# A change to a kernel

A Trainium2 kernel in raw Bass. Each change is traced through the code before it is run; then its result is given, and at the end why.

## The inputs

From the reference program:

~~~python
D_MODEL = 1024
BATCH = 1
SEQ = 256
DEPTH = 2
HEAD_DIM = 64
N_Q_HEADS = 8
N_KV_HEADS = 2
GQA_GROUP = N_Q_HEADS // N_KV_HEADS
ATTN_WIDTH = N_Q_HEADS * HEAD_DIM
KV_WIDTH = N_KV_HEADS * HEAD_DIM
QKV_COLS = ATTN_WIDTH + 2 * KV_WIDTH
CONV_WIDTH = D_MODEL - ATTN_WIDTH
IN_COLS = QKV_COLS + 3 * CONV_WIDTH
D_FF = 2752
BLOCK = 128
WINDOW = 128
N_BUCKETS = 32
MAX_DISTANCE = 128
GRID_W = 64
ROPE_THETA = 10000.0
SHORT_K = 3
HYENA_EMB = 33
HYENA_FILTER_WIDTH = 64
HYENA_MIN_DECAY = math.log(1e-2) / 0.3
HYENA_MAX_DECAY = math.log(1e-2) / 1.5
EPS = 1e-6
NEG_INF = -1e30
N_EVEN = (DEPTH + 1) // 2
N_ODD = DEPTH // 2
DA_HEADS = 4
DA_HEAD_DIM = 64
DA_WIDTH = DA_HEADS * 2 * DA_HEAD_DIM
CONV_CH = 512
CONV_WIDTH_2 = 31
SB_HEADS = 8
SB_HEAD_DIM = 64
SB_WIDTH = SB_HEADS * SB_HEAD_DIM
N_BRANCH = 3
Q_BLOCK = 128
MAX_POS_OFFSET = 1024
NEG_INF_2 = -1e30
IN_SIZES = (DA_WIDTH, DA_WIDTH, DA_WIDTH, 2 * CONV_CH, SB_WIDTH, SB_WIDTH, SB_WIDTH, N_BRANCH * D_MODEL)
def setup_inputs(seed=0):
    out = dict(first_inputs(seed))
    for name, value in second_inputs(seed + 1).items():
        if name != "x":
            out[name + "_2"] = value
    return out
def setup_inputs(seed=0):
    import zlib
    import numpy as np
    out = dict(_drawn_inputs(seed))
    spreads = {}
    factors = {'a_qk_g': 8.0,
     'a_sink': 8.0,
     'b_conv_b': 5.237,
     'c_qk_g': 8.0,
     'd_conv_b': 2.849,
     'd_f_b1': 3.05,
     'd_f_b2': 3.098,
     'd_f_b3': 3.26,
     'd_f_freq': 4.104,
     'norm_mix_g_2': 6.403,
     'qn_g_2': 8.0,
     'kn_g_2': 8.0,
     'lam_q1_2': 5.177,
     'lam_k1_2': 7.996,
     'lam_q2_2': 4.604,
     'lam_k2_2': 8.0,
     'subln_g_2': 6.625,
     'b_dw_2': 5.596,
     'conv_ln_g_2': 8.0,
     'conv_ln_b_2': 8.0,
     'b_proj_b_2': 6.734}
    for name, (base, spread) in spreads.items():
        noise = np.random.default_rng([zlib.crc32(name.encode()), seed]).standard_normal(out[name].shape)
        drawn = base * np.exp(spread * noise) if base else spread * noise
        out[name] = __import__('jax').numpy.asarray(drawn.astype(out[name].dtype))
    for name, factor in factors.items():
        out[name] = (out[name] * factor).astype(out[name].dtype)
    return out
~~~

## The kernel

This version passes the check below. Parts that the changes do not touch are left out, as marked.

~~~python
from contextlib import ExitStack
import math
import numpy as np
import concourse.bass as bass
from concourse import mybir
F32 = mybir.dt.float32
F32R = mybir.dt.float32r
I32 = mybir.dt.int32
ACT = mybir.ActivationFunctionType
ALU = mybir.AluOpType
AX = mybir.AxisListType.X
P = 128
D = 1024
KD = D // P
T = 256
TB = T // P
DEPTH = 2
# ... lines 18 to 20 left out
N_EXPERTS = 64
# ... lines 22 to 39 left out
WIDE_FROM, NARROW_FROM = 15, 31
WIDE, NARROW = 128, 64
assert TOP * T // (WIDE_FROM + 1) <= WIDE and TOP * T // (NARROW_FROM + 1) <= NARROW
GATHERED = N_EXPERTS - WIDE_FROM
BATCHES = [range(i, min(i + 4, GATHERED)) for i in range(0, GATHERED, 4)]
LISTED = {(2 + i // 2, i % 2): range(2 * i, min(2 * i + 2, len(BATCHES))) for i in range((len(BATCHES) + 1) // 2)}
def routed_order():
    gathered = []
    for i in range(NARROW_FROM - WIDE_FROM):
        gathered += [("wide", WIDE_FROM + i), ("narrow", NARROW_FROM + 2 * i), ("narrow", NARROW_FROM + 2 * i + 1)]
    gathered.append(("narrow", N_EXPERTS - 1))
# ... lines 51 to 57 left out
ORDER = routed_order()
def nth(layer, i, total):
    return 16 * (layer * ((total + 1 - i % 2) // 2) + i // 2 + 1)
def gathers(n):
# ... lines 62 to 68 stand in the diff
    [("norm_mix_g_2", 16), ("norm_ffn_g_2", 16), ("b_dw_2", 8), ("conv_ln_g_2", 8), ("conv_ln_b_2", 8),
     ("b_proj_b_2", 16), ("subln_g_2", 2), ("a_qk_g", 2), ("c_qk_g", 2), ("qn_g_2", 2), ("kn_g_2", 2)],
    [("w_dw_2.0", 124)],
# ... lines 72 to 84 left out
MATS = ["ident", "flip", "ones", "heads", "axial", "rotate", "later", "all_later"]
def constants():
    f = np.float32
    i = np.arange(P)
    mats = {
        "ident": np.eye(P),
# ... lines 91 to 119 left out
    both = np.repeat(ang.T, 2, axis=0)
    both = np.concatenate([both, both], axis=0)
# ... lines 122 to 126 left out
    before = (k[:, None] < q[None, :]).astype(float).reshape(TB, P, T).transpose(1, 0, 2)
# ... lines 128 to 172 left out
def build(nc, A, out):
    ctx = ExitStack()
    with ctx:
# ... lines 176 to 179 left out
        def rounded(name, shape, over, at=0):
            return nc.alloc_sbuf_tensor_at(name, shape, F32R, offset=place[over] + 4 * at)
        def sem(name):
            return ctx.enter_context(nc.semaphore(name))
# ... lines 184 to 186 left out
        work = sb("work", [P, 78, T])
# ... lines 188 to 190 left out
        pT = sb("pT", [P, 2, TB, T])
        sq = pb[:, :, :, :].rearrange("p a b t -> p (a b) t")
        silu = pb[:, 0]
        hid = rounded("hid", [P, 2, T], "pb", 2 * T)
        gated = pT[:, 1]
        rt = pb[:, 2:4, :, :].rearrange("p a b t -> p (a b t)")[:, 0:12 * N_EXPERTS].rearrange("p (n e) -> p n e", e=N_EXPERTS)
# ... lines 197 to 204 left out
        std = sb("std", [P, T])
        rstd = sb("rstd", [P, T])
        wr = sb("wr", [P, KD, N_EXPERTS])
        br = sb("br", [P, DEPTH, N_EXPERTS])
# ... lines 209 to 212 left out
        slot_tok = sb("slot_tok", [P, GATHERED], I32)
        slot_gate = sb("slot_gate", [P, GATHERED])
        expert_at = sb("expert_at", [P, N_EXPERTS], I32)
        bank = [ctx.enter_context(nc.psum_tensor(f"bank{i}", [P, 512], F32)) for i in range(8)]
        M = {n: mats[:, i, :] for i, n in enumerate(MATS)}
        iota, earlier, fold = sort[:, 0:P], sort[:, P:2 * P], sort[:, 2 * P:2 * P + NARROW]
        own = sort[:, 2 * P + NARROW:2 * P + NARROW + 1]
        tok_ids = sort[:, 2 * P + NARROW + 1:2 * P + NARROW + 3]
        own_few = sort[:, 2 * P + NARROW + 3:2 * P + NARROW + 4]
# ... lines 222 to 226 left out
        lam = columns(DEPTH)
        lsum = columns(2 * DEPTH)
# ... lines 229 to 231 left out
        subg = columns(DEPTH)
# ... lines 233 to 237 left out
        def tiles(a, n):
            return work[:, a:a + n, :]
# ... lines 240 to 249 left out
        pos_i = work[:, TRIG + 1, :].bitcast(I32)
        hi = rounded("hi", [P, 6, KD * P], "work")
        hh = rounded("hh", [P, KD, T], "work", 24 * T)
        h_lo = rounded("h_lo", [P, KD, T], "h")
        ring_lo = rounded("ring_lo", [P, RING, SLAB], "ring")
# ... lines 255 to 257 left out
        hid_lo = rounded("hid_lo", [P, 2, T], "work", 70 * T)
        assert place["vp"] == place["kz"] + 4 * 8 * T and place["macc"] == place["wmod"] + 4 * 2 * D
        far_up = nc.alloc_sbuf_tensor_at("far_up", [P, 2, SLAB], F32, offset=place["kz"])
        far_up_lo = rounded("far_up_lo", [P, 2, SLAB], "kz")
        far_down = tiles(48, 8).rearrange("p a t -> p (a t)")
        far_down_lo = rounded("far_down_lo", [P, SLAB], "work", 48 * T)
        hi_far = rounded("hi_far", [P, 4, KD * P], "work", 32 * T)
        rows = tiles(56, 8).rearrange("p a t -> p (a t)").rearrange("p (b d) -> p b d", b=TB)
        og = rounded("og", [P, 2, D], "work", 56 * T)
        tok_gate = rounded("tok_gate", [P, TB, GATHERED, 4], "axial")
        got = nc.alloc_sbuf_tensor_at("got", [P, 2, D], F32, offset=place["wmod"])
        hg = rounded("hg", [P, 2, KD * P], "macc")
        pre = nc.alloc_sbuf_tensor_at("pre", [P, 2 * T], F32, offset=place["macc"] + 4 * 2 * D)
        hidden_few = nc.alloc_sbuf_tensor_at("hidden_few", [P, T], F32, offset=place["macc"] + 4 * (2 * D + 2 * T))
# ... lines 272 to 278 stand in the diff
            return tiles(a, 8).rearrange("p a t -> p (a t)").rearrange("p (r c) -> p r c", c=CW)
        ztok = tiles(SQ1, 4).rearrange("p a t -> p (a t)").rearrange("p (b c) -> p b c", b=TB)
        prod = four(6)
        def softplus(i):
            return tiles(RS2 + 4 + 2 * (i % 2), 2)
        def va(b, i):
            return work[:, 8 + 2 * (i // 2) + b, (i % 2) * P:(i % 2 + 1) * P]
        pb_flat = pb[:, :, :, :].rearrange("p a b t -> p (a b t)")
        pT_flat = pT[:, :, :, :].rearrange("p a b t -> p (a b t)")
        def pb_rows(g):
            return pb_flat[:, g * P:(g + 1) * P]
        lam_rows = tiles(MASKS, 2).rearrange("p a t -> p (a t)").rearrange("p (l v d) -> p l v d", l=DEPTH, v=4)
        lam_prod = work[:, MASKS + 2, :].rearrange("p (n d) -> p n d", d=HEAD)
# ... lines 292 to 296 left out
        fw4 = tiles(68, 4).rearrange("p a t -> p (a t)")[0:64, :]
        fh = [h[0:64, 5 + n, :] for n in range(3)]
        froot, frecip = (tiles(n, 2).rearrange("p a t -> p (a t)") for n in (0, 2))
# ... lines 300 to 306 stand in the diff
            sem(n) for n in ("up_done", "silu_done", "gated_done", "hid_done", "down_done"))
        hi_done, lo_done, hid_parts, h_split = (sem(n) for n in ("hi_done", "lo_done", "hid_parts", "h_split"))
        x_done = sem("x_done")
        sums_done = sem("sums_done")
        mod_full = [sem(f"mod_full{i}") for i in range(2)]
        mod_step, mod_summed = sem("mod_step"), sem("mod_summed")
        first_mod = sem("first_mod")
        first_gate, gate_scaled = sem("first_gate"), sem("gate_scaled")
        sq_done, ms_done, std_done, rstd_done, scaled_done, h_ready = (
            sem(n) for n in ("sq_done", "ms_done", "std_done", "rstd_done", "scaled_done", "h_ready"))
        proj_done, proj_taken = sem("proj_done"), sem("proj_taken")
        dve_step, act_step = sem("dve_step"), sem("act_step")
        cond_in, spectrum_in, table_done = (sem(n) for n in ("cond_in", "spectrum_in", "table_done"))
        consts_in, vecs_in, x_in, filter_in, masks_in, router_in, gates_out, window_out, bias_in = (
# ... lines 321 to 330 stand in the diff
        out_half, og_hi_done, og_done, spread_done, scattered = (
            sem(n) for n in ("out_half", "og_hi_done", "og_done", "spread_done", "scattered"))
        turned, columns_done, cond_done, zeroed = (sem(n) for n in ("turned", "columns_done", "cond_done", "zeroed"))
        f_mm, f_arg, f_sin, f_dec, f_sq, f_std, f_norm, f_kf = (
            sem(n) for n in ("f_mm", "f_arg", "f_sin", "f_dec", "f_sq", "f_std", "f_norm", "f_kf"))
        lam_exp = sem("lam_exp")
        red_done, trig_done, gates_turned = sem("red_done"), sem("trig_done"), sem("gates_turned")
        out_turned, out_copied, out_stored = (sem(n) for n in ("out_turned", "out_copied", "out_stored"))
# ... lines 339 to 349 left out
        for s in range(SECTIONS):
# ... lines 351 to 366 left out
            elif kind == "moe":
                n = len(ORDER)
# ... lines 369 to 374 left out
                for u, (what, _) in enumerate(ORDER):
# ... lines 376 to 455 left out
        AB = dict(sq=2, ms=3, std=3, qn=5, kz=1, s_done=8, mx_done=8, p_done=16, pn_done=16, t_done=8, pT_done=8,
                  pv_done=8, o_taken=4, conv=4, es=8)
        CD = dict(sq=2, ms=3, std=3, qn=5, rot=3, kz=1, s_done=8, mx_done=8, p_done=16, pn_done=16, t_done=8, pT_done=8,
                  pv_done=8, o_taken=4, conv=4, z=1, zt=2, ztok=2, uf=4, prod=4, y=4)
        MIX2 = dict(sq=2, ms=4, std=4, qn=8, rot=4, kz=2, dw=4, tap=TAPS * CT - CT, mean=1, csub=4, csq=1, var=1, lnd=5, lnx=4,
                    s_done=8, mx_done=8, p_done=16, pn_done=8, t_done=4, pT_done=4, pv_done=12, o_taken=8, osq=1,
                    oms=2, ostd=2, suba=4, zs=8, sp=8, pre=24, suf=8, arg=8, aexp=8, fin=8, gsig=1, merged=1)
        ROUTE = dict(hh=KD, logits=1, sig=1, rows=1, taken=4, chosen=1, gt=1, sorted=1, ranked=1, masked=1, counted=1, placed=1,
                     turned=1, copied=1, picks=2 * len(BATCHES), summed=len(BATCHES), slots=1)
        class Signals:
            def __init__(self, prefix, totals):
                self.totals = totals
                self.sems = {n: sem(prefix + n) for n in {n: 0 for stage in totals for n in stage}}
# ... lines 469 to 493 left out
        def _(sp):
# ... lines 495 to 499 left out
            def small_loads():
# ... lines 501 to 517 left out
                sp.dma_start(sink, A["a_sink"][0].partition_broadcast(P)).then_inc(masks_in, 16)
                sp.dma_start(invf, A["k_inv"]).then_inc(masks_in, 16)
                sp.dma_start(tie[:, :], A["k_tie"]).then_inc(masks_in, 16)
                sp.dma_start(sort[:, :], A["k_sort"]).then_inc(sort_in, 16)
                sp.dma_start(pos_i, A["positions_2"][0].partition_broadcast(P)).then_inc(masks_in, 16)
                for l in range(DEPTH):
                    sp.dma_start(br[:, l, :], A["b_router_2"][l].partition_broadcast(P)).then_inc(masks_in, 16)
                    for v, name in enumerate(("lam_q1_2", "lam_k1_2", "lam_q2_2", "lam_k2_2")):
                        sp.dma_start(lam_rows[:, l, v, :], A[name][l].partition_broadcast(P)).then_inc(masks_in, 16)
# ... lines 527 to 594 left out
        def _(pool):
# ... lines 596 to 608 left out
            def routed_layer(l):
                pool.wait_ge(rows_in, 32 * (l + 1))
                pool.wait_ge(*XS[7 + 2 * l]("slots", 1))
                for n, (what, rank) in enumerate(ORDER):
# ... lines 613 to 615 left out
                    if p >= 2:
                        pool.wait_ge(turned_in, 2 * (GATHERED * l + p - 1))
                    pool.indirect_dma_start(got[0:m, p % 2, :], None, rows_dram[l].ap(),
                                            bass.IndirectOffsetOnAxis(slot_tok[0:m, rank - WIDE_FROM:rank - WIDE_FROM + 1], 0)).then_inc(got_in[p % 2], 16)
            def clear_keys():
                pool.wait_ge(down_done, plan[8]["tile0"])
                pool.memset(kz[:, :, :], 0.0).then_inc(kz_cleared, 1)
                pool.memset(vp[:, :, :], 0.0).then_inc(kz_cleared, 1)
            pool.wait_ge(zeroed, 5)
            for l in range(DEPTH):
                pool.dma_start(rows_dram[l].ap()[0:1, :], kz[0:1, 0:4, :].rearrange("p a t -> p (a t)")).then_inc(zero_row_in, 16)
            pool.wait_ge(zero_row_in, 16 * DEPTH)
# ... lines 628 to 642 left out
        def _(pe):
# ... lines 644 to 719 left out
            def first_up(sec, m):
                slots, counts = [q[0] for q in sec["slabs"][0]], first_counts(sec)
# ... lines 722 to 868 left out
                        ins = pe.transpose(bank[4 + b][:, t * P:(t + 1) * P], tiles(U_CD, 12)[:, 4 + t, b * P:(b + 1) * P], M["ident"])
# ... lines 870 to 882 left out
            def mixer2(sec, X):
# ... lines 884 to 919 left out
                for i in range(4):
# ... lines 921 to 928 left out
                    for b in range(TB):
                        ins = pe.matmul(bank[3][:, 0:T], va(b, i), pT[:, i % 2, b, :], start=(b == 0), stop=(b == TB - 1))
# ... lines 931 to 933 left out
                pairs(M["ones"], tiles(SQ2, 4), 4, X["oms"], 0)
# ... lines 935 to 946 left out
                for i in range(8):
# ... lines 948 to 951 left out
                    pe.matmul(bank[2][:, 0:T], M["later"], m[:, 0, :], start=True, stop=False)
                    pe.matmul(bank[2][:, 0:T], M["all_later"], m[:, 1, :], start=False, stop=True)
                    pe.matmul(bank[2][:, T:2 * T], M["later"], m[:, 1, :], start=True, stop=True).then_inc(X["suf"], 1)
# ... lines 955 to 961 left out
                    for b in range(TB):
                        ins = pe.matmul(bank[3][:, 0:T], vp[:, 8 * b + i, :], pT[:, i % 2, b, :], start=(i % 2 == 0 and b == 0), stop=(i % 2 == 1 and b == TB - 1))
# ... lines 964 to 982 left out
            def router(sec, X):
                s, l = sec["s"], (sec["s"] - 6) // 2
                pe.wait_ge(router_in, 16 * (l + 1))
                for k in range(KD):
                    pe.wait_ge(h_ready, 8 * s + k + 1)
                    for b in range(TB):
                        ins = pe.matmul(bank[2][:, b * N_EXPERTS:(b + 1) * N_EXPERTS], h[:, k, b * P:(b + 1) * P], wr[:, k, :],
# ... lines 990 to 992 left out
                    for b in range(TB):
                        ins = pe.transpose(bank[4 + 2 * b + k // 4][:, (k % 4) * P:(k % 4 + 1) * P], h[:, k, b * P:(b + 1) * P], M["ident"])
                ins.then_inc(X["rows"], 1)
            def turn_gates(X):
                pe.wait_ge(*X("chosen", 1))
                for b in range(TB):
                    pe.transpose(bank[3][0:N_EXPERTS, b * P:(b + 1) * P], rt[:, 8 + b, :], M["ident"])
                for b in range(TB):
                    pe.matmul(bank[3][:, 2 * P:2 * P + N_EXPERTS], M["ones"], rt[:, 4 + b, :], start=(b == 0), stop=(b == TB - 1))
                for b in range(TB):
                    ins = pe.matmul(bank[3][0:N_EXPERTS, 3 * P:3 * P + 1], rt[:, 4 + b, :], M["ones"][:, 0:1], start=(b == 0), stop=(b == TB - 1))
                ins.then_inc(X["gt"], 1)
            def rank_gates(X):
                pe.wait_ge(*X("sorted", 1))
                gates_t, perm = pT_flat[0:N_EXPERTS, 0:T], rt[0:N_EXPERTS, 10, :]
                pe.matmul(bank[2][0:1, 3 * P:3 * P + N_EXPERTS], own[0:N_EXPERTS, :], perm, start=True, stop=True)
                pe.matmul(bank[2][0:WIDE_FROM, P:P + T], perm[:, 0:WIDE_FROM], gates_t, start=True, stop=True)
                for b in range(TB):
                    ins = pe.matmul(bank[2][:, b * N_EXPERTS:(b + 1) * N_EXPERTS], gates_t[:, b * P:(b + 1) * P], perm, start=True, stop=True)
                ins.then_inc(X["ranked"], 1)
            def count_places(X):
                pe.wait_ge(*X("masked", 1))
                pe.matmul(bank[3][:, 0:N_EXPERTS], earlier, rt[:, 0, :], start=True, stop=True)
                pe.matmul(bank[3][:, N_EXPERTS:2 * N_EXPERTS], earlier, rt[:, 1, :], start=True, stop=False)
                pe.matmul(bank[3][:, N_EXPERTS:2 * N_EXPERTS], M["ones"], rt[:, 0, :], start=False, stop=True).then_inc(X["counted"], 1)
            def turn_places(X):
                pe.wait_ge(*X("placed", 1))
                for b in range(TB):
                    ins = pe.transpose(bank[2][0:N_EXPERTS, b * P:(b + 1) * P], rt[:, 2 + b, :], M["ident"])
# ... lines 1022 to 1029 left out
            def routed(sec, X):
                s, l, t0, split = sec["s"], (sec["s"] - 6) // 2, sec["tile0"], sec["split"]
                last = len(ORDER) - 1
                g0 = GATHERED * l
                def turn_rows(n, ended):
                    if not gathers(n + 1):
                        return
                    p, m = GATHER_NO[n + 1], slots(n + 1)
                    if p == 0:
                        pe.wait_ge(*X("slots", 1))
                    pe.wait_ge(got_in[p % 2], nth(l, p, GATHERED))
                    if g0 + ended:
                        pe.wait_ge(og_done, 2 * (g0 + ended))
                    if p:
                        pe.wait_ge(hg_done, 2 * (g0 + p))
                    for k in range(KD):
                        ins = pe.transpose(bank[2 + k // 4][:, (k % 4) * m:(k % 4 + 1) * m], got[0:m, p % 2, k * P:(k + 1) * P], M["ident"][0:m, 0:m])
                        if k % 4 == 3:
                            ins.then_inc(turned_in, 1)
                def up_few(n):
                    p, wide = GATHER_NO[n], ORDER[n][0] == "wide"
                    low = unit_up(slots_of(sec, n)[0], True)
                    pe.wait_ge(hg_done, 2 * (g0 + p + 1))
                    pe.wait_ge(lo_done, split[n, "up", 1, 1])
                    for k in range(KD):
                        w_hi, w_lo = unit_hi(n, k), low[:, :, k, :]
                        if wide:
# ... lines 1057 to 1061 left out
                            both = hg[:, 0, k * P:(k + 1) * P]
                            pe.matmul(bank[0][:, :], both, w_hi, start=(k == 0), stop=False)
                            ins = pe.matmul(bank[0][:, :], both, w_lo, start=False, stop=(k == KD - 1))
# ... lines 1065 to 1070 stand in the diff
                            ins = pe.transpose(bank[1][:, c * P:(c + 1) * P], product[:, c * P:(c + 1) * P], M["ident"])
                    else:
# ... lines 1073 to 1079 stand in the diff
                    p, m = GATHER_NO[n], slots(n)
                    slab = sec["slabs"][n][2]
                    w = unit_down(slab[0])
                    pe.wait_ge(hid_done, t0 + 2 * n + 2)
                    here(slab)
                    if p:
                        pe.wait_ge(og_done, 2 * (g0 + p))
                    if gathers(n + 1) and gathers(n + 2):
                        pe.wait_ge(hg_done, 2 * (g0 + p + 3))
# ... lines 1089 to 1094 left out
                def scatter(n):
                    p, parts = GATHER_NO[n], 2 if slots(n) == WIDE else 1
                    pe.wait_ge(og_done, 2 * (g0 + p + 1))
                    pe.wait_ge(spread_done, g0 + p + 1)
                    for d in range(KD):
                        o = bank[4 + d // 2][:, (d % 2) * T:(d % 2 + 1) * T]
                        for part in range(parts):
                            ins = pe.matmul(o, og[:, part, d * P:(d + 1) * P], spread[:, p % 2, :], start=False, stop=False, skip_group_check=True)
# ... lines 1103 to 1135 left out
                for n in range(2, last + 1):
                    if gathers(n):
                        up_few(n)
                        turn_rows(n, GATHER_NO[n - 1])
                        if gathers(n - 1) and gathers(n - 2):
# ... lines 1141 to 1143 left out
                    else:
                        up_dense(n, 0)
                        if gathers(n - 1) and gathers(n - 2):
# ... lines 1147 to 1152 stand in the diff
                        if gathers(n - 1):
                            scatter(n - 1)
                        down_dense(n, 0)
# ... lines 1156 to 1171 left out
            for b in range(TB):
                for half in range(2):
                    pe.wait_ge(x_done, 8 * (SECTIONS + 1))
                    for k in range(4):
                        ins = pe.transpose(bank[2 * b + half][:, k * P:(k + 1) * P], x[:, 4 * half + k, b * P:(b + 1) * P], M["ident"])
                    ins.then_inc(out_turned, 1)
        @block.scalar
        def _(act):
            steps = [0]
            def then(ins):
                steps[0] += 1
                ins.then_inc(act_step, 1)
                act.wait_ge(act_step, steps[0])
# ... lines 1185 to 1221 left out
            def more_setup():
                act.wait_ge(window_out, 1)
                act.dma_start(window_dram.ap(), distance).then_inc(window_out, 16)
                act.wait_ge(red_done, 1 + 2 * DEPTH)
                act.activation(lsum, lsum, ACT.Exp).then_inc(lam_exp, 1)
            def norm(sec):
# ... lines 1228 to 1240 left out
                act.activation(std[:, :], bank[2][:, 0:T], ACT.Sqrt, bias=eps, scale=1.0 / D).then_inc(std_done, 1)
# ... lines 1242 to 1248 left out
            def split_up(slots, t, count=None, m=P):
                for j in range(2):
                    if count is not None:
                        act.wait_ge(full[slots[j]], count(j))
                    act.activation(up_hi(j, t, m), up_half(slots[j], t, m), ACT.Copy).then_inc(hi_done, 1)
# ... lines 1254 to 1259 left out
            def first_halves(sec, part=None):
                m = REST_T if sec["kind"] == "ffn" else P
                slots, counts = [q[0] for q in sec["slabs"][0]], [q[1] for q in sec["slabs"][0]]
                if part != 1:
                    split_up(slots, 0, lambda j: counts[j], m)
                if part != 0:
                    split_up(slots, 1, None, m)
                    split_down(slots[2], 0, None, counts[2], m)
# ... lines 1268 to 1323 left out
            def copy_turned(X, i, used):
# ... lines 1325 to 1327 left out
                act.activation(pT[:, i % 2, :, :].rearrange("p b t -> p (b t)"), bank[2][:, :], ACT.Copy).then_inc(X["pT_done"], 1)
# ... lines 1329 to 1369 left out
            def mixer2(sec, X):
# ... lines 1371 to 1376 left out
                roots(X, "ms", "std", tiles(RS2, 8), 8, 1.0 / HEAD)
# ... lines 1378 to 1383 left out
                act.activation(std[:, :], bank[3][:, 0:T], ACT.Sqrt, bias=eps, scale=1.0 / CW).then_inc(X["lnd"], 1)
# ... lines 1385 to 1434 left out
            def router(sec, X):
# ... lines 1436 to 1440 left out
                act.activation(rt[:, 0:2, :].rearrange("p a e -> p (a e)"), bank[2][:, 0:2 * N_EXPERTS], ACT.Sigmoid).then_inc(X["sig"], 1)
                if l + 1 < DEPTH:
# ... lines 1443 to 1448 left out
                act.wait_ge(zero_row_in, 16 * DEPTH)
                for b in range(TB):
                    act.dma_start(rows_dram[l].ap()[1 + b * P:1 + (b + 1) * P, :], rows[:, b, :]).then_inc(rows_in, 16)
            def routed(sec, X):
                l, t0, slabs, silu0 = (sec["s"] - 6) // 2, sec["tile0"], sec["slabs"], sec["silu0"]
                g0, last = GATHERED * l, len(ORDER) - 1
                dense = [n for n in range(len(ORDER)) if not gathers(n)]
# ... lines 1456 to 1470 left out
                def split_down(n, t):
                    slot, count, _ = slabs[n][2]
                    if n:
                        act.wait_ge(down_done, t0 + 2 * dense[dense.index(n) - 1] + t + 1)
                    act.wait_ge(full[slot], count)
# ... lines 1476 to 1483 stand in the diff
                    p, wide = GATHER_NO[n], slots(n) == WIDE
                    for half in range(2):
                        act.wait_ge(turned_in, 2 * (g0 + p) + half + 1)
                        if wide:
# ... lines 1488 to 1492 left out
                def out_hi(n):
                    if not gathers(n):
                        return
                    p, m = GATHER_NO[n], slots(n)
                    gate = slot_gate[0:m, ORDER[n][1] - WIDE_FROM:ORDER[n][1] - WIDE_FROM + 1]
                    for half in range(2):
                        if half == 0:
                            act.wait_ge(out_half, g0 + p + 1)
# ... lines 1501 to 1503 left out
                def middle(n):
                    act.wait_ge(up_done, t0 + 2 * n + 2)
                    if slots(n) == WIDE:
                        act.activation(pre[:, 0:T], bank[0][:, 0:T], ACT.Silu).then_inc(pre_done, 1)
# ... lines 1508 to 1513 stand in the diff
                    else:
                        act.activation(product[:, 0:P], bank[1][:, 0:P], ACT.Silu).then_inc(product_done, 1)
                silu_dense(0, 0)
# ... lines 1517 to 1519 left out
                act.dma_start(gates_dram.ap()[l][0:WIDE_FROM, :], pT_flat[0:WIDE_FROM, T:2 * T]).then_inc(gates_out, 16)
# ... lines 1521 to 1525 left out
                for n in range(1, last + 1):
                    if gathers(n):
                        split_ups(n + 1, 0)
                        middle(n)
                        columns_hi(n + 1)
# ... lines 1531 to 1539 stand in the diff
                            act.wait_ge(hid_done, t0 + 2 * dense[rank] + 2)
                            load_gates(rank + 1)
                        silu_dense(n, 0)
                        split_down(n, 0)
                        split_down(n, 1)
                        split_ups(n + 1, 0)
                        out_hi(n - 1)
# ... lines 1547 to 1560 stand in the diff
            for sec, X in zip(plan, XS):
                s = sec["s"]
                if s == 6:
                    act.wait_ge(x_done, KD * (s + 1))
# ... lines 1565 to 1568 left out
                if s == 6:
                    act.wait_ge(red_done, 1 + 2 * DEPTH + 1)
# ... lines 1571 to 1585 left out
        def _(dve):
            steps = [0]
            def then(ins):
                steps[0] += 1
                ins.then_inc(dve_step, 1)
                dve.wait_ge(dve_step, steps[0])
# ... lines 1592 to 1627 left out
            def setup():
# ... lines 1629 to 1636 left out
                for n in range(3):
                    dve.wait_ge(f_mm, 1 + n)
                    then(dve.tensor_scalar(std[0:64, :], bank[1][0:64, 0:T], fcol[0:64, n:n + 1], fcol[0:64, 3:4], ALU.add, ALU.mult))
                    wrap(fh[n], std[0:64, :], rstd[0:64, :]).then_inc(f_arg, 1)
# ... lines 1641 to 1673 left out
            def more_setup():
                dve.wait_ge(masks_in, 16 * (4 + 5 * DEPTH))
                dve.tensor_scalar(nsink, sink, -1.0, None, ALU.mult).then_inc(red_done, 1)
                for l in range(DEPTH):
# ... lines 1678 to 1682 left out
                for l in range(DEPTH):
                    then(dve.tensor_scalar(subg[:, l:l + 1], col("subln_g_2", l), 1.0 - lambda_init(l), None, ALU.mult))
                dve.wait_ge(lam_exp, 1)
                for l in range(DEPTH):
# ... lines 1687 to 1704 left out
            def norm(sec):
# ... lines 1706 to 1711 left out
                dve.reciprocal(rstd[:, :], std[:, :]).then_inc(rstd_done, 1)
# ... lines 1713 to 1733 left out
            def lo_up(slots, t, split, m=P):
                for j in range(2):
                    dve.wait_ge(hi_done, split(j))
                    dve.tensor_tensor(up_half(slots[j], t, m, ring_lo), up_half(slots[j], t, m), up_hi(j, t, m), ALU.subtract).then_inc(lo_done, 1)
# ... lines 1738 to 1740 left out
            def first_halves(sec, part=None):
                m = REST_T if sec["kind"] == "ffn" else P
                slots, counts = [q[0] for q in sec["slabs"][0]], first_counts(sec)
# ... lines 1744 to 1817 left out
            def head_norms(X, dst, nq, nk, gq, gk, rs):
                for j in range(0, nq + nk, 2):
                    m = min(2, nq + nk - j)
                    dve.wait_ge(*X("std", j // 2 + 1))
# ... lines 1822 to 1837 left out
            def mixer1(sec, X):
# ... lines 1839 to 1872 left out
                def conv_tile(t):
                    if ab:
                        then(dve.tensor_tensor(U[:, t, :], work[:, 10 + t, :], work[:, 14 + t, :], ALU.mult))
                        conv3(U[:, 4 + t, :], U[:, t, :], "b_conv_w", CT, "b_conv_b", t)
                        dve.tensor_tensor(h[:, 4 + t, :], U[:, 4 + t, :], work[:, 6 + t, :], ALU.mult).then_inc(X["conv"], 1)
# ... lines 1878 to 1895 left out
                if not ab:
# ... lines 1897 to 1907 left out
                    for t in range(CT):
# ... lines 1909 to 1911 left out
                        dve.tensor_tensor(h[:, 4 + t, :], work[:, SQ1 + t, :], U[:, t, :], ALU.mult).then_inc(X["conv"], 1)
# ... lines 1913 to 1919 left out
            def tables():
                then(dve.tensor_copy(trig[:, 0, :], pos_i))
                then(dve.tensor_scalar(trig[:, 0, :], trig[:, 0, :], invf, None, ALU.mult))
                wrap(trig[:, 1, :], trig[:, 0, :], work[:, SQ2, :]).then_inc(red_done, 1)
            def mixer2(sec, X):
# ... lines 1925 to 1935 left out
                if l:
                    dve.wait_ge(kz_cleared, 2)
# ... lines 1938 to 1974 left out
                if l == 0:
                    dve.wait_ge(masks_in, 16 * (4 + 5 * DEPTH) + 16)
# ... lines 1977 to 2025 left out
                for i in range(8):
# ... lines 2027 to 2033 left out
                    dve.tensor_tensor(pT[:, i % 2], lb, before, ALU.mult).then_inc(X["fin"], 1)
                dve.wait_ge(*X("gsig", 1))
                for br_ in range(3):
                    for m in range(KD):
                        j = 28 + 4 * br_ + m // 2
                        dve.wait_ge(proj_done, sec["proj0"] + j + 1)
                        src, g = bank[4 + j % 4][:, (m % 2) * T:(m % 2 + 1) * T], work[:, 32 + KD * br_ + m, :]
                        dst = h[:, m, :] if br_ == 0 else work[:, SQ2 + m, :]
# ... lines 2042 to 2060 left out
            def router(sec, X):
# ... lines 2062 to 2066 left out
                then(dve.tensor_tensor(biased, sc, br[:, l, :].unsqueeze(1).to_broadcast([P, TB, N_EXPERTS]), ALU.add))
# ... lines 2068 to 2074 left out
                others, mine = by_group.unsqueeze(2).to_broadcast([P, TB, G, G]), by_group.unsqueeze(3).to_broadcast([P, TB, G, G])
                gt, eq = (rt[:, n:n + 2, :].rearrange("p b (g j) -> p b g j", j=G) for n in (6, 10))
                ties = tie[:, :].rearrange("p (g j) -> p g j", j=G).unsqueeze(1).to_broadcast([P, TB, G, G])
# ... lines 2078 to 2082 left out
                then(dve.tensor_tensor(eq, others, mine, ALU.is_equal))
# ... lines 2084 to 2088 left out
                then(dve.tensor_tensor(m3, b3, keep.unsqueeze(2).to_broadcast([P, TB * G, G]), ALU.mult))
                then(dve.tensor_tensor(m3, m3, off.unsqueeze(2).to_broadcast([P, TB * G, G]), ALU.add))
# ... lines 2091 to 2105 left out
            def rank_experts(X):
                E = N_EXPERTS
                mine, place_of, key, above, perm = rsm[0:E, 0:1], rsm[0:E, 1:2], rt[0:E, 6, :], rt[0:E, 7, :], rt[0:E, 10, :]
                dve.wait_ge(sort_in, 16)
                dve.wait_ge(*X("gt", 1))
                dve.tensor_copy(pT_flat[0:E, 0:T], bank[3][0:E, 0:T])
                then(dve.scalar_tensor_tensor(out=mine, in0=bank[3][0:E, 3 * P:3 * P + 1], scalar=float(E), in1=own[0:E, :], op0=ALU.mult, op1=ALU.subtract))
# ... lines 2113 to 2115 left out
                dve.tensor_scalar(perm, iota[0:E, 0:E], place_of, None, ALU.is_equal).then_inc(X["sorted"], 1)
            def take_ranked(X):
                E = N_EXPERTS
# ... lines 2119 to 2122 left out
                dve.tensor_copy(pT_flat[0:WIDE_FROM, T:2 * T], bank[2][0:WIDE_FROM, P:P + T]).then_inc(gates_turned, 1)
# ... lines 2124 to 2126 left out
                for b in range(TB):
                    ins = dve.tensor_copy(tok_gate[:, b, :, 0:4:3], tok_ids[:, b:b + 1].unsqueeze(2).to_broadcast([P, GATHERED, 2]))
                then(ins)
            def place_tokens(X):
                at = rt[:, 2:4, :].rearrange("p b e -> p (b e)")
                dve.wait_ge(*X("counted", 1))
                then(dve.scalar_tensor_tensor(out=at, in0=bank[3][:, 0:2 * N_EXPERTS], scalar=1.0, in1=rt[:, 0:2, :].rearrange("p b e -> p (b e)"),
                                              op0=ALU.add, op1=ALU.mult))
# ... lines 2135 to 2141 stand in the diff
                        dve.wait_ge(*X("summed", i - 1))
                    for b in range(TB):
                        m = len(BATCHES[i])
                        at = rt[:, 2 + b, WIDE_FROM + 4 * i:WIDE_FROM + 4 * i + m]
                        dve.tensor_tensor(picks[:, 2 * (i % 2) + b, 0:m, :], at.unsqueeze(2).to_broadcast([P, m, P]), iota.unsqueeze(1).to_broadcast([P, m, P]),
                                          ALU.is_equal).then_inc(X["picks"], 1)
            def keep_slots(X):
                dve.wait_ge(*X("summed", len(BATCHES)))
                found = bank[3][:, P:P + 4 * GATHERED].rearrange("p (e c) -> p e c", c=4)
                then(dve.tensor_copy(slot_gate[:, :], found[:, :, 1]))
                dve.tensor_copy(slot_tok[:, :], found[:, :, 0])
                dve.tensor_tensor(slot_gate[:, :], found[:, :, 2], slot_gate[:, :], ALU.add).then_inc(X["slots"], 1)
            def routed(sec, X):
                l, t0, slabs, split, silu0 = (sec["s"] - 6) // 2, sec["tile0"], sec["slabs"], sec["split"], sec["silu0"]
                g0, last = GATHERED * l, len(ORDER) - 1
                dense = [n for n in range(len(ORDER)) if not gathers(n)]
                def hidden_dense(n, t):
# ... lines 2159 to 2161 left out
                    if n:
                        v = ORDER[n][1] % 2
                        if t == 0:
                            dve.wait_ge(gates_in[v], nth(l, ORDER[n][1], WIDE_FROM))
# ... lines 2166 to 2185 left out
                def columns_lo(n):
                    if not gathers(n):
                        return
                    p = GATHER_NO[n]
                    for half in range(2):
                        dve.wait_ge(hg_hi_done, 2 * (g0 + p) + half + 1)
                        if slots(n) == WIDE:
# ... lines 2193 to 2198 left out
                def out_lo(n):
                    if not gathers(n):
                        return
                    p, m = GATHER_NO[n], slots(n)
                    gate = slot_gate[0:m, ORDER[n][1] - WIDE_FROM:ORDER[n][1] - WIDE_FROM + 1]
                    for half in range(2):
                        c = slice(half * 512, (half + 1) * 512)
                        dve.wait_ge(og_hi_done, 2 * (g0 + p) + half + 1)
                        low = og[:, 1, c] if m == WIDE else og[m:P, 0, c]
                        dve.scalar_tensor_tensor(out=low, in0=bank[2 + half][0:m, :], scalar=gate, in1=og[0:m, 0, c],
# ... lines 2209 to 2218 stand in the diff
                hidden_dense(0, 1)
                lo_down(0, 1)
                lo_ups(1, 0)
                lo_ups(1, 1)
                for n in range(1, last + 1):
                    if gathers(n):
                        p = GATHER_NO[n]
                        lo_ups(n + 1, 0)
                        if slots(n) == WIDE:
                            dve.wait_ge(pre_done, g0 + p + 1)
# ... lines 2229 to 2234 left out
                        if slots(n) == NARROW:
                            dve.wait_ge(product_done, g0 + p + 1)
# ... lines 2237 to 2279 left out
def kernel(**inputs):
# ... lines 2281 to 2284 left out
    for name, a in {**inputs, **constants()}.items():
        a = np.ascontiguousarray(a)
        arrays["in_" + name] = a
        A[name] = nc.dram_tensor("in_" + name, a.shape, mybir.dt.from_np(a.dtype), kind="ExternalInput").ap()
    out = nc.dram_tensor("out_0", (1, T, D), F32, kind="ExternalOutput").ap()
# ... lines 2290 to 2292 left out
~~~

## The check

Each version is built for the chip and then run in the instruction-level simulator with its race detector on. The run must end, and the outputs must be finite and agree with the reference within bounds. A version can fail by a data race, a semaphore race, a deadlock, NaN or inf, wrong values, a read of memory that it has not written, or a refusal by the build. The simulator fills memory that was never written with NaN and refuses most reads of bytes that still belong to an earlier tile. The race detector takes semaphore waits and drains, with what follows from them, as order. Queue order serves between TensorE's matmuls and transposes, except in the row-tile case below; on another engine it does not order a compute instruction's write after an earlier compute instruction's read, whatever the distance. It also counts as data races, when nothing orders them, two engines on one PSUM bank and 32-partition quadrant, reads included; two matmuls from different row tiles of one tiling mode into one bank and quadrant; and two Pool instructions in which different Q7 cores both read or both write the same 16 partitions, the cores being counted from each operand's start partition. A wait on an engine's compute instruction covers its earlier compute instructions. Most reads of SBUF or PSUM bytes last written under another tensor's name are refused, padding included.

## Change 1, to the kernel above

~~~diff
--- before.py
+++ after.py
@@ -62,7 +62,6 @@
     return n < len(ORDER) and ORDER[n][0] in ("wide", "narrow")
 def slots(n):
     return WIDE if ORDER[n][0] == "wide" else NARROW
-RANKS = [r for k, r in ORDER if k in ("wide", "narrow")]
 GATHER_NO = {n: sum(k in ("wide", "narrow") for k, _ in ORDER[:n]) for n in range(len(ORDER) + 1)}
 GROUPS = [
     [("norm_g", 48), ("b_conv_w", 12), ("b_conv_b", 4), ("d_conv_w", 36), ("d_conv_b", 12), ("d_skip", 4)],
@@ -272,7 +271,8 @@
         product = nc.alloc_sbuf_tensor_at("product", [P, T], F32, offset=place["macc"] + 4 * (2 * D + 3 * T))
         picks = rounded("picks", [P, 4, 4, P], "wmod")
         spread = rounded("spread", [P, 2, T], "axial")
-        places = [work[:, 65, :], std[:, :]]
+        place_rows = rounded("place_rows", [P, T], "pT")
+        rank_row = rounded("rank_row", [P, N_EXPERTS], "work", 65 * T)
         glu = tiles(16, CT)
         ya, yc = tiles(0, 4), tiles(20, 4)
         def four(a):
@@ -300,7 +300,6 @@
         window, distance = pT_flat[0:NQ, 0:512], pT_flat[0:NQ, 512:1024]
         window_dram = nc.dram_tensor("window_scratch", [NQ, 512], F32, kind="Internal")
         gates_dram = nc.dram_tensor("gates_scratch", [DEPTH, N_EXPERTS, T], F32, kind="Internal")
-        places_dram = nc.dram_tensor("places_scratch", [DEPTH, N_EXPERTS, T], F32, kind="Internal")
         rows_dram = [nc.dram_tensor(f"rows_scratch{l}", [1 + T, D], F32, kind="Internal") for l in range(DEPTH)]
         full = [sem(f"slab_full{i}") for i in range(RING + 3)]
         up_done, silu_done, gated_done, hid_done, down_done = (
@@ -321,10 +320,9 @@
             sem(n) for n in ("consts_in", "vecs_in", "x_in", "filter_in", "masks_in", "router_in", "gates_out",
                              "window_out", "bias_in"))
         gates_in = [sem(f"gates_in{v}") for v in range(2)]
-        places_in = [sem(f"places_in{v}") for v in range(2)]
         got_in = [sem(f"got_in{v}") for v in range(2)]
-        sort_in, zero_row_in, rows_in, places_out, kz_cleared = (
-            sem(n) for n in ("sort_in", "zero_row_in", "rows_in", "places_out", "kz_cleared"))
+        sort_in, zero_row_in, rows_in, kz_cleared = (
+            sem(n) for n in ("sort_in", "zero_row_in", "rows_in", "kz_cleared"))
         order_ready = sem("order_ready")
         turned_in, hg_hi_done, hg_done = sem("turned_in"), sem("hg_hi_done"), sem("hg_done")
         pre_done, product_done, few_turned = sem("pre_done"), sem("product_done"), sem("few_turned")
@@ -1065,6 +1063,10 @@
                     ins.then_inc(up_done, 2)
                 def turn_few(n):
                     p, wide = GATHER_NO[n], ORDER[n][0] == "wide"
+                    if p == 0:
+                        pe.wait_ge(*X("copied", 1))
+                    else:
+                        pe.wait_ge(spread_done, g0 + p)
                     if wide:
                         pe.wait_ge(product_done, g0 + p + 1)
                         for c in range(2):
@@ -1073,7 +1075,9 @@
                         pe.wait_ge(pre_done, g0 + p + 1)
                         for c in range(4):
                             ins = pe.matmul(bank[1][:, c * NARROW:(c + 1) * NARROW], pre[:, c * P:(c + 1) * P], fold, start=True, stop=True)
-                    ins.then_inc(few_turned, 1)
+                    rank = ORDER[n][1]
+                    pe.matmul(bank[1][:, T:2 * T], rank_row[0:N_EXPERTS, rank:rank + 1].to_broadcast([N_EXPERTS, P]), place_rows[0:N_EXPERTS, :],
+                              start=True, stop=True).then_inc(few_turned, 1)
                 def finish(n, last=False):
                     if not gathers(n):
                         return down_dense(n, 1, last)
@@ -1147,6 +1151,8 @@
                             scatter(n - 2)
                         finish(n - 1)
                         sum_slots(X, LISTED.get((n, 0), ()))
+                        if gathers(n - 1):
+                            pe.wait_ge(spread_done, g0 + GATHER_NO[n])
                         up_dense(n, 1)
                         sum_slots(X, LISTED.get((n, 1), ()))
                         turn_rows(n, GATHER_NO[n])
@@ -1476,8 +1482,6 @@
                     act.activation(down_hi(t), unit_down(slot)[:, t, :], ACT.Copy).then_inc(hi_done, 1)
                 def load_gates(rank):
                     act.dma_start(gates[:, rank % 2, :], gates_dram.ap()[l][rank:rank + 1, :].partition_broadcast(P)).then_inc(gates_in[rank % 2], 16)
-                def load_places(p):
-                    act.dma_start(places[p % 2], places_dram.ap()[l][RANKS[p]:RANKS[p] + 1, :].partition_broadcast(P)).then_inc(places_in[p % 2], 16)
                 def columns_hi(n):
                     if not gathers(n):
                         return
@@ -1508,6 +1512,7 @@
                     else:
                         act.activation(pre[:, :], bank[0][:, :], ACT.Copy).then_inc(pre_done, 1)
                 def turned_few(n):
+                    act.wait_ge(spread_done, g0 + GATHER_NO[n] + 1)
                     act.wait_ge(few_turned, g0 + GATHER_NO[n] + 1)
                     if slots(n) == WIDE:
                         act.activation(hidden_few[:, :], bank[1][:, 0:T], ACT.Copy).then_inc(hid_done, 2)
@@ -1531,9 +1536,6 @@
                         split_ups(n + 1, 1)
                         out_hi(n - 1)
                         turned_few(n)
-                        if 1 <= GATHER_NO[n] < GATHERED - 1:
-                            act.wait_ge(spread_done, g0 + GATHER_NO[n])
-                            load_places(GATHER_NO[n] + 1)
                     else:
                         rank = ORDER[n][1]
                         if 1 <= rank < WIDE_FROM - 1:
@@ -1547,14 +1549,8 @@
                         silu_dense(n, 1)
                         columns_hi(n + 1)
                         split_ups(n + 1, 1)
-                        if n == 2:
-                            act.wait_ge(*X("copied", 1))
-                            act.dma_start(places_dram.ap()[l], pT_flat[0:N_EXPERTS, 0:T]).then_inc(places_out, 16)
                         if n == 3:
-                            act.wait_ge(places_out, 16 * (l + 1))
                             act.wait_ge(rows_in, 16 * TB * (l + 1))
-                            load_places(0)
-                            load_places(1)
             setup_loads()
             load_router(0)
             setup()
@@ -2135,7 +2131,8 @@
                 dve.tensor_scalar(at, at, -1.0, None, ALU.add).then_inc(X["placed"], 1)
             def copy_places(X):
                 dve.wait_ge(*X("turned", 1))
-                dve.tensor_copy(pT_flat[0:N_EXPERTS, 0:T], bank[2][0:N_EXPERTS, 0:T]).then_inc(X["copied"], 1)
+                then(dve.tensor_copy(rank_row[0:N_EXPERTS, :], M["ident"][0:N_EXPERTS, 0:N_EXPERTS]))
+                dve.tensor_copy(place_rows[0:N_EXPERTS, :], bank[2][0:N_EXPERTS, 0:T]).then_inc(X["copied"], 1)
             def pick_slots(X, batches):
                 for i in batches:
                     if i >= 2:
@@ -2209,10 +2206,10 @@
                                                  op0=ALU.mult, op1=ALU.subtract).then_inc(og_done, 1)
                 def spread_slots(n):
                     p = GATHER_NO[n]
-                    dve.wait_ge(places_in[p % 2], nth(l, p, GATHERED))
+                    dve.wait_ge(few_turned, g0 + p + 1)
                     if g0 + p >= 2:
                         dve.wait_ge(scattered, g0 + p - 1)
-                    dve.tensor_scalar(spread[:, p % 2, :], places[p % 2], own if slots(n) == WIDE else own_few, None, ALU.is_equal).then_inc(spread_done, 1)
+                    dve.tensor_scalar(spread[:, p % 2, :], bank[1][:, T:2 * T], own if slots(n) == WIDE else own_few, None, ALU.is_equal).then_inc(spread_done, 1)
                 rank_experts(X)
                 hidden_dense(0, 0)
                 take_ranked(X)
~~~

### Trace

1. The hunks in order.
- `RANKS` goes.
- `places` (work row 65 and `std`) is replaced by F32R `place_rows` [P, 256] at the start of `pT` and F32R `rank_row` [P, 64] at work row 65.
- `places_dram`, `places_in` and `places_out` go.
- `turn_few` gains a wait (`copied` or `spread_done`) and a matmul into `bank[1][:, T:2*T]`, which now carries `few_turned`.
- A dense unit after a gathered one waits on `spread_done` before `up_dense(n, 1)`.
- ACT loses `load_places`, its `copied` wait and the store; `turned_few` gains a `spread_done` wait.
- `copy_places` writes `rank_row` and `place_rows`.
- `spread_slots` waits on `few_turned` and reads PSUM bank 1.

2. Does any use of a removed name remain? The increments of `places_in` and `places_out` were in `load_places` and the store. Their waits were in `spread_slots` and at `n == 3`. All of these go together. The wait `rows_in, 16 * TB * (l + 1)` stays. Nothing printed names `RANKS` afterwards.

3. Is the new matmul right in shape and value? `rank_row` holds the 64×64 identity. For rank 15, the stationary operand `rank_row[0:64, 15:16]` broadcast to [64, 128] is one at partition 15 and zero elsewhere, for all 128 columns. The moving operand is `place_rows[0:64, :]`, 64×256. Every output partition therefore gets row 15. The last, rank 63, picks partition 63, still inside 64. The removed `RANKS[p]` is the same `ORDER[n][1]`. Places are -1 or small integers; one product is by one and the rest by zero, so the row survives rounding to F32R.

4. Is each operand legal? Both inputs are F32R in SBUF starting at partition 0. The output is fp32, 256 columns, bytes 1024 to 2047 of one bank. The Trainium skill limits a matmul's output to one bank, and this stays inside it. A zero column step lies within what an access pattern can express on dim 1; the partition dim still steps one row. DVE's new PSUM tensor input is the only one in its instruction, with `own` an SBUF pointer scalar, so the one-PSUM-tensor rule holds.

5. Who writes the new names before the first read? `copy_places` writes partitions 0 to 63 of both, under the names that PE reads. The first goes through `then`, the second increments `copied`. PE at p = 0 waits `copied`; p = 1 and later follow in its own order. `place_rows` covers the same bytes as `pT_flat[0:E, 0:T]`, whose gate values PE reads in `rank_gates`. That is complete before `ranked`, and `turned` comes later, so the overwrite is ordered. ACT's `gates_out` DMA reads columns T to 2T, which are disjoint. `gated` is `pT[:, 1]`, columns 512 to 1023, also disjoint.

6. Does something overwrite these bytes during the routed stage? Printed work aliases give `hi` 0–23, `hh` 24–31, `hi_far` 32–47, `far_down` 48–55, `og` 56–63, `hid_lo` from 70. Row 65 is free of them and already held `places[0]`. The definition of `gates` is left out, so its place is not known. The old code held places in `pT` columns 0 to 255 until the store at n = 2; the new code holds them to the end. No printed writer touches them in between.

7. Can DVE's read of bank 1 meet ACT or PE? `turned_few` waits `spread_done, g0 + p + 1` before ACT reads bank 1, so DVE's spread read precedes it. Both wait `few_turned`, which sits on the last PE write. For narrow units DVE's later read follows ACT's `product_done` and ends in `hid_done`, which `finish` awaits on PE. PE's next write to bank 1 is in the next `turn_few`, behind `spread_done, g0 + p`, or in `up_dense(n, 1)`, behind `g0 + GATHER_NO[n]`. For gathered n-1 numbered p, `GATHER_NO[n]` is p + 1, the right count. That `up_dense(n, 0)` keeps off bank 1 is in left-out lines.

8. Do the two groups in bank 1 harm each other? The fold or transpose results occupy columns 0 to 255 and are closed; `start=True` on the place matmul clears bits, not data. No later accumulation resumes the closed group. The place matmul uses rows 0 to 63 against the full array of the fold. Both begin at row 0, so they are not two different row tiles of one mode.

9. Is there a cycle of waits? Take narrow p = 1. PE `turn_few` waits `pre_done` from ACT `middle` and `spread_done` of p = 0; it issues `few_turned`. DVE `spread_slots` needs `few_turned`. ACT `turned_few` needs `spread_done`, then raises `product_done`. DVE has `dve.wait_ge(product_done, g0 + p + 1)` under `if slots(n) == NARROW`. If `spread_slots(n)` came after that wait, DVE would hold ACT and ACT would hold DVE for ever. The call is not printed near it: lines 2229 to 2234 stand before the wait, 2237 to 2279 after. For a wide unit `product_done` must likewise come from DVE before its `few_turned` wait. The call's place is unseen, so no failure follows from a printed line.

10. Does `scattered` close a cycle now that ACT depends on the spread? At gather p, DVE waits `scattered, g0 + p - 1`, the scatter of p - 2. With n-1 and n-2 gathered, PE has the condition `gathers(n - 1) and gathers(n - 2)` for that scatter in iteration n, its body being left out. A dense unit scatters `n - 2` and then `n - 1` before the next gather. At p = 2 the count needed is 1; at p = 48 it is 47, already issued if `turn_few(n)` follows the scatter. The scatter itself waits `og_done` from the previous unit's `out_lo`, which depends on nothing of unit n's spread. This is free of a cycle as far as it is printed.

11. The second layer: `few_turned` and `spread_done` use g0 = 49. PE's p = 0 waits layer 1's `copied`. DVE rewrites `place_rows` only after `turned` of layer 1, a PE increment that follows all of layer 0's PE reads. The second `spread_slots` then waits `few_turned, 50`, its first increment in layer 1.

12. Did ACT's removed `copied` wait guard something else? It guarded the store out of `pT`, which is gone. PE's reuse of bank 2 in `turn_rows` waits `slots`, which DVE raises after `copy_places` has read bank 2. That remains closed.

13. Weighing: no printed line gives a failure. The riskiest new access is DVE's read of bank 1 beside ACT's read, closed by `act.wait_ge(spread_done, g0 + GATHER_NO[n] + 1)`. The remaining danger is a deadlock if `spread_slots(n)` stands after the narrow `product_done` wait; next, a hidden writer of the first 256 columns of `pT`. The forecast is a pass.

Verdict before the run: it passes the check (chance of passing: 73 in 100).

### Result

The version passed the check. It also gave the right result on a Trainium2 chip.

## Why change 1 passed

A near version failed with a data race:

~~~text
PsumBankConflict: PSUM bank conflict (core 0): Activation READ(bank1) and the earlier DVE READ(bank1) both use PSUM bank 1, partitions 0-31, and nothing orders them: the earlier instruction is DVE instruction #1712 and engine Activation is only synchronized with DVE instructions through #1707.
[cut]
~~~

From that version to this one:

~~~diff
--- before.py
+++ after.py
@@ -1513,4 +1513,5 @@
                         act.activation(pre[:, :], bank[0][:, :], ACT.Copy).then_inc(pre_done, 1)
                 def turned_few(n):
+                    act.wait_ge(spread_done, g0 + GATHER_NO[n] + 1)
                     act.wait_ge(few_turned, g0 + GATHER_NO[n] + 1)
                     if slots(n) == WIDE:
~~~

The risky place is PSUM bank 1. After the change, PE's place matmul writes `bank[1][:, T:2 * T]`, DVE's `spread_slots` reads it there, and ACT's `turned_few` reads `bank[1]` columns from 0. Disjoint columns do not help: the PSUM page says two engines on one bank and quadrant collide, reads against reads included, and the check counts it as a race.

Both readers wait on `few_turned`, which orders each after PE but not against the other. The line `act.wait_ge(spread_done, g0 + GATHER_NO[n] + 1)` does that: `spread_done` rides on DVE's `tensor_scalar`, so ACT starts only after that read ends. The near version lacks exactly this line, and its message names the pair kinds: Activation READ(bank1) against an earlier DVE READ(bank1), DVE #1712, synchronized only through #1707. That #1712 is the spread read is likely; the message does not name the source line.

PE's next writes are held by `pe.wait_ge(spread_done, g0 + p)` and, before a dense unit's `up_dense(n, 1)`, by `pe.wait_ge(spread_done, g0 + GATHER_NO[n])`. In the kernel before the change, `spread_slots` read `places[p % 2]` in SBUF, so DVE's spread did not touch the bank.

The trace in hindsight. Step 7 decided it and step 13 named the line that the near version lacks. Recounted: `GATHER_NO[n]` is p + 1 when unit n-1 has number p, g0 is 49 in the second layer, and at p = 48 the `scattered` wait is for 47. Steps 6, 7, 9 and 10 rested partly on left-out lines: a hidden writer of `pT`, the bank of `up_dense(n, 0)`, the place of the `spread_slots` call, and the body of the scatter branch. The pass settles these doubts for the simulator, and the correct chip run agrees: no deadlock and no lost place rows.

To carry over. When an operand moves from SBUF into a PSUM bank that another engine also reads, check that the two reads are ordered with each other, since a shared wait on the producer orders neither against the other. Check also that the bank's next writer waits for both.
